# A change to a kernel

A Trainium2 kernel in Tile for eight cores. Each change is traced through the code before it is run; then its result is given, and at the end why.

## The inputs

From the reference program:

~~~python
D_MODEL = 2048
BATCH = 1
SEQ = 256
DEPTH = 1
CHUNK = 64
D_BRANCH = D_MODEL // 2
HEAD_DIM = 64
RWKV_HEADS = D_BRANCH // HEAD_DIM
ATTN_HEADS = D_BRANCH // HEAD_DIM
LORA_DECAY = 64
LORA_ICLR = 64
DECAY_SCALE = 0.606531
PAST_CHUNKS = 8
PAST = PAST_CHUNKS * CHUNK
BAND = (PAST_CHUNKS + 1) * CHUNK
REL_CLIP = 256
N_BRANCH = 2
NORM_EPS = 1e-6
GN_EPS = 64e-5
IN_SIZES = (D_BRANCH,) * 8 + (D_MODEL,) * 2
D_IN = sum(IN_SIZES)
kernel_name = "hybrid_rwkv7_chunkattn_gated_block"
_first_inputs = setup_float32
_narrow_inputs = setup_float32
~~~

The reference program's inputs, by name, type and shape, before any split over the cores:

~~~text
x: bfloat16 [1, 256, 2048]
pre_norm_g: bfloat16 [1, 2048]
post_norm_g: bfloat16 [1, 2048]
w_in: bfloat16 [1, 2048, 12288]
mu_rkv: bfloat16 [1, 3, 1024]
mu_wa: bfloat16 [1, 2, 2048]
w0: bfloat16 [1, 1024]
w1: bfloat16 [1, 2048, 64]
w2: bfloat16 [1, 64, 1024]
a0: bfloat16 [1, 1024]
a1: bfloat16 [1, 2048, 64]
a2: bfloat16 [1, 64, 1024]
k_k: bfloat16 [1, 1024]
k_a: bfloat16 [1, 1024]
r_k: bfloat16 [1, 16, 64]
ln_x_g: bfloat16 [1, 1024]
ln_x_b: bfloat16 [1, 1024]
rel_bias: bfloat16 [1, 16, 513]
w_branch_rwkv: bfloat16 [1, 1024, 2048]
w_branch_attn: bfloat16 [1, 1024, 2048]
b_merge: bfloat16 [1, 2, 2048]
w_out: bfloat16 [1, 2048, 2048]
~~~

## The kernel

This version passes the check below.

~~~python
from concourse import mybir
import concourse.bass as bass
BF = mybir.dt.bfloat16
F = mybir.dt.float32
A = mybir.AluOpType
AF = mybir.ActivationFunctionType
X = mybir.AxisListType.X
GROUPS = [list(range(8))]
DECAY = 0.606531
def input_shard_spec():
    a = ("core_a", "core_b", "hbm")
    return {
        "mu_rkv": (None, None, a),
        "w0": (None, a), "a0": (None, a), "k_k": (None, a), "k_a": (None, a),
        "ln_x_g": (None, a), "ln_x_b": (None, a),
        "w2": (None, None, a), "a2": (None, None, a),
        "r_k": (None, a, None), "rel_bias": (None, a, None),
        "w_branch_rwkv": (None, None, a), "w_branch_attn": (None, None, a),
        "b_merge": (None, None, a), "w_out": (None, None, a),
        "post_norm_g": (None, a),
    }
def kernel(tc, ins, outs):
    with tc.sbuf_pool(name="sb", bufs=1) as sb, tc.psum_pool(name="ps", bufs=1) as pp:
        with tc.manual_schedule(engines={mybir.EngineType.PE}):
            _body(tc, ins, outs, sb, pp)
def _body(tc, ins, outs, sb, pp):
    nc = tc.nc
    V, S, P, PE = nc.vector, nc.scalar, nc.gpsimd, nc.tensor
    out = outs[0]
    TAGS = {"w_r": "wr", "evr": "wr", "w_k": "wk", "eva": "wk",
            "w_qa": "wqa", "evo0": "wqa", "w_ka": "wka", "evo1": "wka"}
    def T(shape, dt, name):
        return sb.tile(shape, dt, name=name, tag=TAGS.get(name, name))
    BUFS = {"c": 2, "pj": 2, "at": 2, "inv": 2}
    def PS(tag, dt=F):
        return pp.tile([128, 512 if dt == F else 1024], dt, name=tag, tag=tag, bufs=BUFS[tag])
    def mm(o, l, r, start=True, stop=True, **k):
        PE.matmul(o, l, r, start=start, stop=stop, **k)
    gm = T([12, 512], BF, "gm")
    nc.scalar.dma_start(out=gm[0:4, :], in_=ins["pre_norm_g"][0].rearrange("(q c) -> q c", q=4))
    nc.scalar.dma_start(out=gm[4:12, :], in_=ins["mu_wa"][0].rearrange("b (q c) -> (b q) c", q=4))
    xv = ins["x"][0].rearrange("(t p) d -> p t d", p=128)
    xq = [T([128, 2, 512], BF, f"x{q}") for q in range(4)]
    w1a1 = T([128, 2, 16, 64], BF, "w1a1")
    def load_x(q):
        nc.sync.dma_start(out=xq[q][:], in_=xv[:, :, 512 * q:512 * q + 512])
    load_x(0)
    for b, n in enumerate(("w1", "a1")):
        nc.sync.dma_start(out=w1a1[:, b].rearrange("p (q i) c -> p q i c", q=4),
                          in_=ins[n][0].rearrange("(q p i) c -> p q i c", q=4, p=128))
    for q in (1, 2, 3):
        load_x(q)
    pid = nc.sync.partition_id()
    rows = T([32, 128], BF, "rows")
    w2a2 = T([128, 128], BF, "w2a2")
    tiny = [(w2a2[0:64, :], ins["w2"][0]), (w2a2[64:128, :], ins["a2"][0]), (rows[0:3, :], ins["mu_rkv"][0])]
    late = []
    for i, n in enumerate(["w0", "a0", "k_k", "k_a", "ln_x_g", "ln_x_b"]):
        (tiny if i < 2 else late).append((rows[3 + i:4 + i, :], ins[n][:, :]))
    late.append((rows[9:10, :], ins["r_k"].rearrange("o h n -> o (h n)")))
    late.append((rows[10:14, :], ins["b_merge"][0].rearrange("b (t p) -> (b t) p", p=128)))
    def load_tiny(n):
        for _ in range(n):
            o, i = tiny.pop(0)
            nc.sync.dma_start(out=o, in_=i)
    wv = ins["w_in"][0].rearrange("(q p i) c -> p q i c", q=4, p=128)
    wg = {}
    def load_w(name, j):
        wg[name] = T([128, 16, 128], BF, "w_" + name)
        for q in range(4):
            nc.sync.dma_start(out=wg[name][:, 4 * q:4 * q + 4], in_=wv[:, q, :, bass.ds(pid * 128 + j * 1024, 128)])
            if tiny:
                load_tiny(1)
    load_w("k", 1)
    load_w("v", 2)
    load_w("r", 0)
    load_w("qa", 4)
    load_w("ka", 5)
    load_w("zr", 3)
    wb = {}
    def load_m(n, j):
        wg[n] = T([128, 16, 256], BF, "w_" + n)
        for q in range(4):
            nc.sync.dma_start(out=wg[n][:, 4 * q:4 * q + 4], in_=wv[:, q, :, bass.ds(pid * 256 + 8192 + j * 2048, 256)])
    def load_b(n, key):
        wb[n] = T([128, 8, 256], BF, "wb_" + n)
        nc.sync.dma_start(out=wb[n][:], in_=ins[key][0].rearrange("(r p) c -> p r c", p=128))
    load_m("ma", 1)
    bw = T([128, 2, 384], BF, "bw")
    rb = ins["rel_bias"]
    for h in range(2):
        rbv = rb[0, h:h + 1, 1:2]
        nc.sync.dma_start(out=bw[:, h, :], in_=bass.AP(rbv.tensor, rbv.offset, [[1, 128], [1, 384]]))
    load_w("va", 6)
    load_w("za", 7)
    load_b("a", "w_branch_attn")
    load_m("mr", 0)
    load_b("r", "w_branch_rwkv")
    wo = T([128, 16, 256], BF, "wo")
    nc.sync.dma_start(out=wo[:], in_=ins["w_out"][0].rearrange("(k p) c -> p k c", p=128))
    gpb = T([128, 256], BF, "gpb")
    gpv = ins["post_norm_g"]
    nc.sync.dma_start(out=gpb[:], in_=gpv[0:1, :].to_broadcast([128, 256]))
    ones = T([128, 128], BF, "ones")
    ident = T([128, 128], BF, "ident")
    V.memset(ones[:], 1.0)
    P.affine_select(ident[:], ones[:], [[-1, 128]], A.is_equal, 0.0, base=0, channel_multiplier=1)
    I32 = mybir.dt.int32
    ti, si, xi = (T([128, 64], I32, n) for n in ("ti", "si", "xi"))
    P.iota(ti[:], [[1, 64]], base=0, channel_multiplier=0)
    P.iota(si[:], [[0, 64]], base=0, channel_multiplier=1)
    V.tensor_scalar(si[:], si[:], 63, None, A.bitwise_and)
    V.tensor_tensor(xi[:], ti[:], si[:], A.bitwise_xor)
    tf, sf, xf = (T([128, 64], F, n) for n in ("tf", "sf", "xf"))
    for o_, i_ in ((tf, ti), (sf, si), (xf, xi)):
        V.tensor_copy(o_[:], i_[:])
    mskT = T([128, 2, 64], BF, "mskT")
    V.tensor_tensor(mskT[:, 0, :], tf[:], sf[:], A.is_gt)
    V.tensor_tensor(mskT[:, 1, :], tf[:], sf[:], A.is_ge)
    V.tensor_tensor(xf[:], xf[:], mskT[:, 0, :], A.mult)
    for o, i in late:
        P.dma_start(out=o, in_=i)
    onesb = T([128, 512], BF, "onesb")
    V.memset(onesb[:], 1.0)
    onesf = T([128, 128], F, "onesf")
    V.memset(onesf[:], 1.0)
    identf = T([128, 128], F, "identf")
    V.tensor_copy(identf[:], ident[:])
    neghalf = T([128, 2], F, "neghalf")
    V.memset(neghalf[:], -0.5)
    bones = T([128, 128], BF, "bones")
    V.memset(bones[:], 0.0)
    V.memset(bones[0:64, 0:64], 1.0)
    V.memset(bones[64:128, 64:128], 1.0)
    hsel = T([128, 2], BF, "hsel")
    V.memset(hsel[:], 0.0)
    V.memset(hsel[0:64, 0:1], 1.0)
    V.memset(hsel[64:128, 1:2], 1.0)
    zeros = T([128, 128], BF, "zeros")
    V.memset(zeros[:], 0.0)
    cmat = T([128, 128], BF, "cmat")
    V.scalar_tensor_tensor(cmat[:], bones[:], -1.0 / 64, ident[:], A.mult, A.add)
    identc2 = T([128, 2, 64], BF, "identc2")
    for i in range(2):
        V.tensor_tensor(identc2[:, i], ident[:, 0:64], ident[:, 64:128], A.add)
    lev = [1, 2, 4, 8, 16, 32]
    lm = {}
    rst = T([128, 4, 65], F, "rst")
    V.memset(rst[:], 1.0)
    V.memset(rst[:, :, 0:1], 0.0)
    hT = T([128, 16, 256], BF, "hT")
    g32 = T([128, 4, 4], F, "g32")
    muwa = T([128, 2, 4, 4], BF, "muwa")
    ssq = T([128, 2, 4], F, "ssq")
    junk = T([128, 512], BF, "junk")
    junka = T([128, 512], BF, "junka")
    wd = T([128, 2, 16, 64], BF, "wd")
    lba = T([128, 257], BF, "lba")
    V.memset(lba[:, 0:1], 0.0)
    E = mybir.EngineType
    warm = T([128, 2], BF, "warm")
    S.activation(warm[:], ones[:, 0:2], AF.Tanh)
    with tc.manual_schedule(engines={E.PE, E.Activation, E.DVE}):
        wps = PS("pj")
        for _ in range(6):
            mm(wps[:, 0:512], ones[:], onesb[:])
        gps = PS("c", BF)
        gpv = gps[:, 0:48].rearrange("p (i n) -> p i n", i=4)
        for i in range(4):
            PE.transpose(gpv[:, i, :], gm[0:12, i::4], ident[0:12, 0:12])
        V.tensor_copy(g32[:], gpv[:, :, 0:4].rearrange("p i q -> p q i"))
        V.tensor_copy(muwa[:], gpv[:, :, 4:12].rearrange("p i (b q) -> p b q i", b=2))
        mu16 = muwa[:].rearrange("p b q i -> p b (q i)")
        def turn(q):
            tp = PS("c" if q % 2 else "at", BF)
            tpv = tp[:].rearrange("p (k t) -> p k t", k=4)
            for i in range(4):
                for j in range(2):
                    PE.transpose(tpv[:, i, 128 * j:128 * j + 128], xq[q][:, j, i::4], ident[:])
            na = 4 if q == 0 else 2
            for i in range(na):
                S.activation(hT[:, 4 * q + i, :], tpv[:, i, :], AF.Copy, scale=g32[:, q, i:i + 1])
            return tpv[:, na:4], na
        def turn_v(q, rest):
            tpv, na = rest
            V.tensor_tensor(hT[:, 4 * q + na:4 * q + 4, :], tpv,
                            g32[:, q, na:4].unsqueeze(2).to_broadcast([128, 4 - na, 256]), A.mult)
        def stat(e, q, j):
            xs_ = xq[q][:, j, :]
            if e is S:
                S.activation(junka[:], xs_, AF.Square, accum_out=ssq[:, j, q:q + 1])
            else:
                V.scalar_tensor_tensor(junk[:], xs_, 1.0, xs_, A.mult, A.mult, accum_out=ssq[:, j, q:q + 1])
        lp1, lp0 = PS("inv"), PS("inv")
        def lora(l, w, q):
            for k in range(4 * q, 4 * q + 4):
                for b in range(2):
                    mm(l[64 * b:64 * b + 64, 0:256], w[:, b, k, :], hT[:, k, :], start=(k == 0), stop=(k == 15))
        def warm_up(n):
            for _ in range(n):
                mm(wps[:, 0:512], ones[:], onesb[:])
        turn(0)
        warm_up(2)
        V.tensor_tensor(wd[:, 0], w1a1[:, 0], mu16[:, 0].unsqueeze(2).to_broadcast([128, 16, 64]), A.mult)
        P.tensor_tensor(wd[:, 1], w1a1[:, 1], mu16[:, 1].unsqueeze(2).to_broadcast([128, 16, 64]), A.mult)
        stat(V, 0, 0)
        turn_v(1, turn(1))
        stat(V, 0, 1)
        stat(V, 1, 0)
        lora(lp0, w1a1, 0)
        turn_v(2, turn(2))
        stat(V, 1, 1)
        stat(S, 2, 1)
        turn_v(3, turn(3))
        stat(V, 2, 0)
        stat(S, 3, 0)
        stat(S, 3, 1)
        lora(lp0, w1a1, 1)
        lora(lp1, wd, 0)
        lora(lp1, wd, 1)
        for q in (2, 3):
            lora(lp0, w1a1, q)
            lora(lp1, wd, q)
        rstd = T([128, 2], F, "rstd")
        V.tensor_reduce(rstd[:], ssq[:], X, A.add)
        V.tensor_scalar(rstd[:], rstd[:], 1.0 / 2048, 1e-6, A.mult, A.add)
        P.tensor_tensor(rstd[:], rstd[:], neghalf[:], A.pow)
        dg = T([128, 2, 128], F, "dg")
        for j in range(2):
            V.tensor_scalar(dg[:, j, :], identf[:], rstd[:, j:j + 1], None, A.mult)
    cb = {}
    for b in lev:
        cb[b] = T([128, 64], BF, f"cb{b}")
        P.tensor_scalar(cb[b][:], xf[:], float(b), None, A.is_ge)
    for b in lev:
        if b == 32:
            lm[b] = cb[b]
        else:
            lm[b] = T([128, 64], BF, f"lm{b}")
            P.tensor_tensor(lm[b][:], cb[b][:], cb[2 * b][:], A.subtract)
    rbc = T([128, 256], F, "rbc")
    def rbc_matmul():
        rps = PS("c")
        mm(rps[:, 0:256], onesf[:], dg[:].rearrange("p a b -> p (a b)"))
        S.activation(rbc[:], rps[:, 0:256], AF.Copy)
    queue = []
    def fill(n):
        while n > 0 and queue:
            try:
                n -= next(queue[0])
            except StopIteration:
                queue.pop(0)
    def drain():
        fill(1 << 20)
    def gproj(w, done, c0=0):
        ps = PS("pj")
        for k_ in range(16):
            mm(ps[:, 0:256], w[:, k_, c0:c0 + 128], hT[:, k_, :], start=(k_ == 0), stop=(k_ == 15))
            if k_ < 15:
                yield 1
        done(ps)
        yield 1
    raws, shf = {}, {}
    for n in "kvr":
        raws[n] = T([128, 257], F, "raw_" + n)
        V.memset(raws[n][:, 0:1], 0.0)
    def shifted(n):
        idx = "rkv".index(n)
        def done(ps):
            raw = raws[n]
            V.tensor_tensor(raw[:, 1:257], ps[:, 0:256], rbc[:], A.mult)
            tmp = T([128, 256], F, "tmp_" + n)
            S.activation(tmp[:], raw[:, 1:257], AF.Copy, scale=vec2[:, idx:idx + 1])
            shf[n] = T([128, 256], BF, "t_" + n)
            V.scalar_tensor_tensor(shf[n][:], raw[:, 0:256], MU(idx), tmp[:], A.mult, A.add)
        return gproj(wg[n], done)
    queue += [shifted("k")]
    fill(15)
    vps = PS("at", BF)
    PE.transpose(vps[:, 0:14], rows[0:14, :], ident[0:14, 0:14])
    vec = T([128, 14], F, "vec")
    V.tensor_copy(vec[:], vps[:, 0:14])
    MU = lambda i: vec[:, i:i + 1]
    KK, KA, LG, LB = vec[:, 5:6], vec[:, 6:7], vec[:, 7:8], vec[:, 8:9]
    vec2 = T([128, 10], F, "vec2")
    V.tensor_scalar(vec2[:, 0:3], vec[:, 0:3], -1.0, 1.0, A.mult, A.add)
    V.tensor_scalar(vec2[:, 3:5], vec[:, 3:5], 0.5, None, A.mult)
    V.tensor_scalar(vec2[:, 5:6], KA, 0.5, None, A.mult)
    V.tensor_scalar(vec2[:, 6:7], KA, -0.5, 1.0, A.mult, A.add)
    bmh = T([128, 4], F, "bmh")
    V.tensor_scalar(bmh[:], vec[:, 10:14], 0.5, None, A.mult)
    rkones = T([128, 128], BF, "rkones")
    V.tensor_scalar(rkones[:], bones[:], vec[:, 9:10], None, A.mult)
    rbc_matmul()
    lt = T([128, 256], BF, "lt")
    V.tensor_tensor(lba[:, 1:257], lp1[:, 0:256], rbc[:], A.mult)
    V.tensor_tensor(lt[:], lp0[:, 0:256], rbc[:], A.mult)
    V.tensor_tensor(lt[:], lt[:], lba[:, 0:256], A.add)
    V.tensor_tensor(lt[:], lt[:], lba[:, 1:257], A.subtract)
    lsb = T([64, 256], BF, "lsb")
    S.activation(lsb[:], lt[0:64, :], AF.Tanh)
    drain()
    k = shf["k"]
    queue += [shifted("v")]
    drain()
    v = shf["v"]
    l2 = PS("c"), PS("c")
    mm(l2[0][:, 0:256], w2a2[0:64, :], lsb[:])
    mm(l2[1][:, 0:256], w2a2[64:128, :], lt[64:128, :])
    tw = T([128, 256], F, "tw")
    ta = T([128, 256], BF, "ta")
    S.activation(tw[:], l2[0][:, 0:256], AF.Tanh, scale=0.5, bias=vec2[:, 3:4])
    S.activation(ta[:], l2[1][:, 0:256], AF.Tanh, scale=0.5, bias=vec2[:, 4:5])
    sq = T([128, 256], BF, "sq")
    S.activation(sq[:], k[:], AF.Square, scale=KK)
    kkr, kf, k2, bb = (T([128, 256], BF, n) for n in ("kkr", "kf", "k2", "bb"))
    V.tensor_scalar(kkr[:], k[:], KK, None, A.mult)
    queue += [shifted("r")]
    fill(8)
    sps = PS("at")
    for j in range(2):
        mm(sps[:, 2 * j:2 * j + 2], sq[:, 128 * j:128 * j + 128], hsel[:])
    nn = T([128, 4], F, "nn")
    V.tensor_scalar(nn[:], sps[:, 0:4], 1e-24, -2.0, A.max, A.mult)
    V.reciprocal(nn[:], nn[:])
    lw = T([128, 4, 65], F, "lw")
    V.memset(lw[:, :, 0:1], 0.0)
    V.tensor_scalar(lw[:, :, 1:65], tw[:].rearrange("p (c t) -> p c t", t=64), -DECAY / 2, -DECAY / 2, A.mult, A.add)
    L5 = T([128, 4, 65], F, "L5")
    fl = lambda t: t.rearrange("p c t -> p (c t)")
    V.tensor_tensor_scan(fl(L5[:]), fl(rst[:]), fl(lw[:]), 0.0, A.mult, A.add)
    c4 = lambda t: t.rearrange("p (c t) -> p c t", t=64)
    eP, eI, eV = (T([128, 256], BF, n) for n in ("eP", "eI", "eV"))
    PC = T([128, 4], F, "PC")
    S.activation(c4(eI[:]), L5[:, :, 1:65], AF.Exp, scale=-1.0)
    S.activation(c4(eV[:]), L5[:, :, 0:64], AF.Exp)
    V.tensor_scalar(kf[:], ta[:], vec2[:, 5:6], vec2[:, 6:7], A.mult, A.add)
    V.scalar_tensor_tensor(bb[:], ta[:], 1.0, kkr[:], A.add, A.mult)
    AR = T([128, 2, 256], BF, "AR")
    bt, kt, be, ke, rk = (T([128, 256], BF, n) for n in ("bt", "kt", "be", "ke", "rk"))
    V.tensor_tensor(bt[:], bb[:], eI[:], A.mult)
    V.tensor_tensor(AR[:, 0, :], kkr[:], eV[:], A.mult)
    qT, kT = T([128, 256], BF, "qT"), T([128, 256], BF, "kT")
    va = T([128, 2, 128], BF, "va")
    def done_q(ps):
        V.scalar_tensor_tensor(qT[:], ps[:, 0:256], 0.125, rbc[:], A.mult, A.mult)
    def done_k(ps):
        V.tensor_tensor(kT[:], ps[:, 0:256], rbc[:], A.mult)
    def gva():
        for j in range(2):
            ps = PS("pj")
            for kb in range(16):
                mm(ps[:, 0:128], hT[:, kb, 128 * j:128 * j + 128], wg["va"][:, kb, :], start=(kb == 0), stop=(kb == 15))
                if kb < 15:
                    yield 0.5
            S.activation(va[:, j, :], ps[:, 0:128], AF.Copy, scale=rstd[:, j:j + 1])
            yield 0.5
    sil = {}
    def gsilu(n):
        def done(ps):
            zs = T([128, 256], F, "zs_" + n)
            V.tensor_tensor(zs[:], ps[:, 0:256], rbc[:], A.mult)
            th = T([128, 256], F, "th_" + n)
            S.activation(th[:], zs[:], AF.Tanh, scale=0.5)
            sil[n] = T([128, 256], F, "sl_" + n)
            V.scalar_tensor_tensor(sil[n][:], th[:], 1.0, zs[:], A.add, A.mult)
        return gproj(wg[n], done)
    tg = {n: T([128, 2, 256], F, "tg" + n) for n in ("ma", "mr")}
    hg = T([128, 2, 256], F, "hg")
    def ggate(n, j):
        bi, js = (0 if n == "mr" else 1), slice(128 * j, 128 * j + 128)
        ps = PS("pj")
        pv = ps[:, 0:256].rearrange("p (c t) -> p c t", c=2)
        for ct in range(2):
            for k_ in range(16):
                mm(pv[:, ct, :], wg[n][:, k_, 128 * ct:128 * ct + 128], hT[:, k_, js], start=(k_ == 0), stop=(k_ == 15))
                if (ct, k_) != (1, 15):
                    yield 0.5
        g = T([128, 2, 128], F, f"g{n}{j}")
        V.tensor_tensor(g[:], pv, rbc[:, js].unsqueeze(1).to_broadcast([128, 2, 128]), A.mult)
        for ct in range(2):
            S.activation(tg[n][:, ct, js], g[:, ct], AF.Tanh, scale=0.5, bias=bmh[:, 2 * bi + ct:2 * bi + ct + 1])
        if n == "mr":
            V.tensor_scalar(hg[:, :, js], tg[n][:, :, js], 0.5, 0.5, A.mult, A.add)
        yield 0.5
    queue += [gproj(wg["qa"], done_q), gproj(wg["ka"], done_k), gsilu("zr"), ggate("ma", 0), ggate("ma", 1), gva(), gsilu("za"),
              ggate("mr", 0)]
    HF = [slice(0, 64), slice(64, 128)]
    def prod(l, i, tag="c"):
        pvs = []
        for h in range(2):
            ps = PS(tag)
            pv = ps[:, 0:128].rearrange("p (j t) -> p j t", j=2)
            for j in range(2):
                for f in range(2):
                    cs = slice(128 * j + 64 * f, 128 * j + 64 * f + 64)
                    mm(pv[HF[f], j, :], l[HF[h], cs], AR[HF[h], i, cs])
            pvs.append(pv)
        return pvs
    def evac(j, o, i):
        if j:
            S.activation(o, i, AF.Copy)
        else:
            V.tensor_copy(o, i)
    while "r" not in shf:
        fill(1)
    r = shf["r"]
    wps = PS("pj")
    def keep_warm(n):
        for _ in range(n):
            mm(wps[:, 0:256], ones[:], onesb[:, 0:256])
    keep_warm(4)
    pvs = prod(bt, 0)
    LabT = T([128, 2, 2, 64], BF, "LabT")
    for j in range(2):
        for h in range(2):
            n1 = nn[:, 2 * j + h:2 * j + h + 1]
            if j:
                S.activation(LabT[:, j, h, :], pvs[h][:, j, :], AF.Copy, scale=n1)
            else:
                V.tensor_scalar(LabT[:, j, h, :], pvs[h][:, j, :], n1, None, A.mult)
    LT = {}
    lab4 = LabT[:].rearrange("p j h t -> p (j h) t")
    TT1 = T([128, 2, 2, 64], BF, "TT1")
    for b in lev:
        LT[b] = T([128, 2, 2, 64], BF, f"LT{b}")
        V.tensor_tensor(LT[b][:].rearrange("p j h t -> p (j h) t"), lab4, lm[b][:].unsqueeze(1).to_broadcast([128, 4, 64]), A.mult)
        if b == 1:
            V.tensor_tensor(TT1[:].rearrange("p j h t -> p j (h t)"), LT[1][:].rearrange("p j h t -> p j (h t)"),
                            identc2[:].rearrange("p h t -> p (h t)").unsqueeze(1).to_broadcast([128, 2, 128]), A.add)
    S.activation(PC[:], L5[:, :, 64], AF.Exp)
    S.activation(c4(eP[:]), L5[:, :, 1:65], AF.Exp)
    V.tensor_tensor(k2[:], k[:], kf[:], A.mult)
    V.tensor_tensor(kt[:], k2[:], eI[:], A.mult)
    V.tensor_tensor(AR[:, 1, :], r[:], eP[:], A.mult)
    pcb = PC[:].unsqueeze(2).to_broadcast([128, 4, 64])
    P.tensor_tensor(c4(be[:]), c4(bt[:]), pcb, A.mult)
    P.tensor_tensor(c4(ke[:]), c4(kt[:]), pcb, A.mult)
    dps = {}
    for c in (1, 2):
        dps[c] = T([128, 128], BF, f"dp{c}")
        P.tensor_scalar(dps[c][:], ident[:], PC[:, c:c + 1], None, A.mult)
    P.tensor_tensor(rk[:], r[:], k2[:], A.mult)
    Wm, Bn, Kn, Vn = {}, {}, {}, {}
    LakT, LrbT, LrkT = (T([128, 2, 2, 64], BF, n) for n in ("LakT", "LrbT", "LrkT"))
    ms = lambda i: mskT[:, i, :].unsqueeze(1).to_broadcast([128, 2, 64])
    def side_lak():
        pvs = prod(kt, 0)
        for h in range(2):
            V.tensor_tensor(LakT[:, :, h, :], pvs[h], ms(0), A.mult)
    def side_nat(j):
        js = slice(128 * j, 128 * j + 128)
        tp = PS("c")
        mm(tp[:, 0:128], v[:, js], cmat[:])
        mm(tp[:, 128:256], AR[:, 0, js], ident[:])
        mm(tp[:, 256:384], ke[:, js], ident[:])
        mm(tp[:, 384:512], be[:, js], ident[:])
        W = T([128, 2, 128], BF, f"W{j}")
        kv = T([128, 2, 128], BF, f"kvn{j}")
        S.activation(kv[:, 1, :], tp[:, 0:128], AF.Copy)
        S.activation(W[:, :, 0:64], tp[:, 128:256].rearrange("p (h d) -> p h d", h=2), AF.Copy)
        V.tensor_copy(kv[:, 0, :], tp[:, 256:384])
        bn = T([128, 2, 64], BF, f"bn{j}")
        for h in range(2):
            V.tensor_scalar(bn[:, h, :], tp[:, 384 + 64 * h:448 + 64 * h], nn[:, 2 * j + h:2 * j + h + 1], None, A.mult)
        Kn[j], Vn[j] = kv[:, 0, :], kv[:, 1, :]
        Bn[j] = bn[:].rearrange("p h d -> p (h d)")
        Wm[j] = W
    def side_lv():
        for j in range(2):
            lv = PS("c")
            for h in range(2):
                for f in range(2):
                    mm(lv[HF[f], 64 * h:64 * h + 64], LakT[HF[f], j, h, :], Vn[j][HF[f], HF[h]])
            evac(j, Wm[j][:, :, 64:128], lv[:, 0:128].rearrange("p (h d) -> p h d", h=2))
    def side_lrb():
        pvs = prod(bt, 1)
        for j in range(2):
            for h in range(2):
                V.scalar_tensor_tensor(LrbT[:, j, h, :], pvs[h][:, j, :], nn[:, 2 * j + h:2 * j + h + 1], mskT[:, 1, :], A.mult, A.mult)
    def side_lrk():
        pvs = prod(kt, 1)
        for h in range(2):
            V.tensor_tensor(LrkT[:, :, h, :], pvs[h], ms(1), A.mult)
    bv = T([128, 256], F, "bv")
    def side_bonus():
        bps = PS("at")
        mm(bps[:, 0:256], rkones[:], rk[:])
        V.tensor_tensor(bv[:], bps[:, 0:256], v[:], A.mult)
    sides = [side_lak, lambda: side_nat(0), lambda: side_nat(1), side_lv, side_lrb, side_lrk, side_bonus]
    def side():
        if sides:
            sides.pop(0)()
    fill(10)
    Tc, TTc = {}, {}
    for j in range(2):
        ps = PS("inv")
        for h in range(2):
            for f in range(2):
                mm(ps[HF[f], 64 * h:64 * h + 64], TT1[HF[f], j, h, :], identc2[HF[f], 0, :])
        t1 = T([128, 2, 64], BF, f"T1_{j}")
        evac(j, t1[:], ps[:, 0:128].rearrange("p (h t) -> p h t", h=2))
        Tc[j], TTc[j] = t1[:], TT1[:, j]
    for b in lev[1:]:
        last = b == lev[-1]
        xs, xp = {}, {}
        for j in range(2):
            xp[j] = PS("inv")
            mm(xp[j][:, 0:128], ident[:], identc2[:].rearrange("p h t -> p (h t)"), stop=False)
        fill(3)
        for j in range(2):
            for h in range(2):
                for f in range(2):
                    mm(xp[j][HF[f], 64 * h:64 * h + 64], LT[b][HF[f], j, h, :], Tc[j][HF[f], h, :], start=False, stop=(h == 1))
            xs[j] = T([128, 2, 64], BF, f"X{b}_{j}")
            evac(j, xs[j][:], xp[j][:, 0:128].rearrange("p (h t) -> p h t", h=2))
        fill(4)
        if b > 2:
            side()
        for j in range(2):
            tps = PS("inv")
            for h in range(2):
                for f in range(2):
                    mm(tps[HF[f], 128 + 64 * h:192 + 64 * h], xs[j][HF[f], h, :], TTc[j][HF[f], h, :])
            if not last:
                for h in range(2):
                    for f in range(2):
                        mm(tps[HF[f], 64 * h:64 * h + 64], TTc[j][HF[f], h, :], xs[j][HF[f], h, :])
            tt = T([128, 2, 2, 64], BF, f"TTn{b}_{j}")
            if last:
                evac(j, tt[:, 1], tps[:, 128:256].rearrange("p (h t) -> p h t", h=2))
            else:
                evac(j, tt[:], tps[:, 0:256].rearrange("p (a h t) -> p a h t", a=2, h=2))
            Tc[j], TTc[j] = tt[:, 0], tt[:, 1]
        fill(2)
        if b > 2:
            side()
    PT = T([128, 2, 2, 256], BF, "PT")
    bias, prb = {}, {}
    for h in range(2):
        for j in range(2):
            n = 128 * (j + 1)
            bt_ = T([128, n], BF, f"bias{h}{j}")
            hi = 255 + 128 * j
            P.tensor_copy(bt_[:], bw[:, h, hi - n + 1:hi + 1][:, ::-1])
            P.memset(bt_[0:64, n - 64:n], -1e30)
            bias[h, j] = bt_
    def score(h, j):
        hs, n = HF[h], 128 * (j + 1)
        sp = PS("at")
        mm(sp[:, 0:n], ident[:], bias[h, j][:], stop=False)
        mm(sp[:, 0:n], qT[hs, 128 * j:128 * j + 128], kT[hs, 0:n], start=False)
        mx = T([128, 1], F, f"mx{h}{j}")
        V.tensor_reduce(mx[:], sp[:, 0:n], X, A.max, negate=True)
        pr = T([128, n], BF, f"pr{h}{j}")
        rsum = T([128, 1], F, f"rsum{h}{j}")
        S.activation(pr[:], sp[:, 0:n], AF.Exp, bias=mx[:], accum_out=rsum[:])
        V.reciprocal(rsum[:], rsum[:])
        pn = T([128, n], BF, f"pn{h}{j}")
        V.tensor_scalar(pn[:], pr[:], rsum[:], None, A.mult)
        prb[h, j] = pn
    def flip(h, j):
        n = 128 * (j + 1)
        tp = PS("inv", BF)
        for kt_ in range(j + 1):
            PE.transpose(tp[:, 128 * kt_:128 * kt_ + 128], prb[h, j][:, 128 * kt_:128 * kt_ + 128], ident[:])
        evac(j, PT[:, h, 0:j + 1, 128 * j:128 * j + 128], tp[:, 0:n].rearrange("p (k q) -> p k q", q=128))
    fill(3)
    G, H, ZT = {}, {}, {}
    flat = lambda t: t.rearrange("p h d -> p (h d)")
    for j in range(2):
        ps = PS("inv")
        for h in range(2):
            for f in range(2):
                mm(ps[HF[f], 128 * h:128 * h + 128], TTc[j][HF[f], h, :], Wm[j][HF[f], h, :])
        gh = T([128, 2, 2, 64], BF, f"GH{j}")
        evac(j, gh[:].rearrange("p a h d -> p h a d"), ps[:, 0:256].rearrange("p (h a d) -> p h a d", h=2, a=2))
        G[j], H[j] = gh[:, 0], gh[:, 1]
    while sides:
        side()
    fill(2)
    MT, St, sps_ = {}, {}, {}
    MTv = {}
    def m_t(c):
        j, rs = c // 2, HF[c % 2]
        ps = PS("inv")
        mm(ps[:, 0:128], ident[:], dps[c][:], stop=False)
        mm(ps[:, 0:128], flat(G[j][rs]), Bn[j][rs], start=False)
        MT[c] = T([128, 128], BF, f"MT{c}")
        V.tensor_tensor(MT[c][:], ps[:, 0:128], bones[:], A.mult)
    def s_local(c):
        j, rs = c // 2, HF[c % 2]
        sps_[c] = PS("c")
        mm(sps_[c][:, 0:128], Bn[j][rs], flat(H[j][rs]), stop=False)
        mm(sps_[c][:, 0:128], Kn[j][rs], Vn[j][rs], start=False, stop=(c == 0))
    def s_step(c):
        if c > 0:
            mm(sps_[c][:, 0:128], MT[c][:], St[c][:], start=False)
        St[c + 1] = T([128, 128], BF, f"St{c + 1}")
        V.tensor_tensor(St[c + 1][:], sps_[c][:, 0:128], bones[:], A.mult)
    def z_t(j):
        z = T([128, 128], BF, f"ZT{j}")
        for f in range(2):
            zp = PS("inv")
            mm(zp[:, 0:64], ident[:], AR[:, 1, 128 * j + 64 * f:128 * j + 64 * f + 64], stop=False)
            for h in range(2):
                mm(zp[HF[h], 0:64], G[j][HF[f], h, :], LrbT[HF[f], j, h, :], start=False, stop=True)
            S.activation(z[:, HF[f]], zp[:, 0:64], AF.Copy)
        ZT[j] = z
    score(0, 0)
    score(0, 1)
    s_local(0)
    s_step(0)
    m_t(1)
    s_local(1)
    m_t(2)
    fill(3)
    s_step(1)
    z_t(0)
    s_local(2)
    flip(0, 0)
    score(1, 0)
    fill(2)
    s_step(2)
    z_t(1)
    flip(0, 1)
    score(1, 1)
    fill(2)
    yr = T([128, 256], BF, "yr")
    yps = {}
    for j in range(2):
        yp = PS("c")
        yps[j] = yp
        mm(yp[:, 0:128], zeros[:], ident[:], stop=False)
        for f in range(2):
            for h in range(2):
                o = yp[HF[f], HF[h]]
                mm(o, LrkT[HF[f], j, h, :], Vn[j][HF[f], HF[h]], start=False, stop=False)
                mm(o, LrbT[HF[f], j, h, :], H[j][HF[f], h, :], start=False, stop=(j == 0 and f == 0 and h == 1))
        for f in range(2):
            c = 2 * j + f
            if c > 0:
                mm(yp[HF[f], 0:128], ZT[j][:, HF[f]], St[c][:], start=False)
    gss = T([128, 2, 2], F, "gss")
    ysq = T([128, 2, 2, 64], BF, "ysq")
    for j in range(2):
        for h in range(2):
            S.activation(ysq[:, j, h, :], yps[j][:, HF[h]], AF.Square, scale=0.125, accum_out=gss[:, j, h:h + 1])
    g4 = gss[:].rearrange("p j h -> p (j h)")
    V.tensor_scalar(g4, g4, 64e-5, None, A.add)
    P.tensor_tensor(g4, g4, neghalf[:, 0:1].to_broadcast([128, 4]), A.pow)
    yns = {}
    for j in range(2):
        yns[j] = T([128, 128], BF, f"yn{j}")
        V.tensor_scalar(yns[j][:, 0:64], yps[j][:, 0:64], gss[:, j, 0:1], None, A.mult)
        S.activation(yns[j][:, 64:128], yps[j][:, 64:128], AF.Copy, scale=gss[:, j, 1:2])
    fill(8)
    gs = T([128, 256], F, "gs")
    for j in range(2):
        js = slice(128 * j, 128 * j + 128)
        ytp = PS("inv", BF)
        PE.transpose(ytp[:, 0:128], yns[j][:], ident[:])
        if j == 0:
            while "zr" not in sil:
                fill(1)
            zr = sil["zr"]
            V.scalar_tensor_tensor(bv[:], bv[:], LB, zr[:], A.add, A.mult)
            V.tensor_scalar(gs[:], zr[:], LG, None, A.mult)
        t1 = T([128, 128], F, f"t1{j}")
        V.tensor_tensor(t1[:], ytp[:, 0:128], gs[:, js], A.mult)
        V.tensor_tensor(yr[:, js], t1[:], bv[:, js], A.add)
    evr = T([128, 8, 256], BF, "evr")
    _bcast(tc, evr, yr[:], "R p t -> S p R t", "r")
    flip(1, 0)
    flip(1, 1)
    while "za" not in sil:
        fill(1)
    fill(4)
    za = sil["za"]
    op_ = PS("at")
    for h in range(2):
        hs = HF[h]
        mm(op_[hs, 0:256], va[:, 0, hs], PT[:, h, 0, :], stop=False)
        mm(op_[hs, 128:256], va[:, 1, hs], PT[:, h, 1, 128:256], start=False)
    ya = T([128, 256], BF, "ya")
    V.scalar_tensor_tensor(ya[:], op_[:, 0:256], 0.5, za[:], A.mult, A.mult)
    eva = T([128, 8, 256], BF, "eva")
    _bcast(tc, eva, ya[:], "R p t -> S p R t", "a")
    ua = T([128, 2, 256], F, "ua")
    evms = {}
    def branch(n, ev, j):
        ps = PS("c")
        pv = ps[:, 0:256].rearrange("p (c t) -> p c t", c=2)
        for ct in range(2):
            for R in range(8):
                mm(pv[:, ct, :], wb[n][:, R, 128 * ct:128 * ct + 128], ev[:, R, 128 * j:128 * j + 128], start=(R == 0), stop=(R == 7))
        return pv
    for j in range(2):
        js = slice(128 * j, 128 * j + 128)
        drain()
        if j == 0:
            queue += [ggate("mr", 1)]
        V.scalar_tensor_tensor(ua[:, :, js], tg["ma"][:, :, js], 1.0, branch("a", eva, j), A.add, A.mult)
        ur = T([128, 2, 128], F, f"ur{j}")
        V.tensor_tensor(ur[:], branch("r", evr, j), hg[:, :, js], A.mult)
        mg = T([128, 2, 128], BF, f"mg{j}")
        V.tensor_tensor(mg[:], ur[:], ua[:, :, js], A.add)
        evms[j] = T([128, 8, 2, 128], BF, f"evm{j}")
        _bcast(tc, evms[j], mg[:], "R p c t -> S p R c t", f"m{j}")
    for j in range(2):
        evm = evms[j]
        wps = PS("c")
        for _ in range(6):
            mm(wps[:, 0:256], ones[:], onesb[:, 0:256])
        om = T([128, 258], BF, f"om{j}")
        ps = PS("at")
        for q in range(16):
            mm(ps[:, 0:256], evm[:, q // 2, q % 2, :], wo[:, q, :], start=(q == 0), stop=(q == 15))
        jk = T([128, 256], BF, f"jk{j}")
        sc = T([128, 1], F, f"sc{j}")
        S.activation(jk[:], ps[:, 0:256], AF.Square, scale=0.5, accum_out=sc[:])
        V.scalar_tensor_tensor(om[:, 0:256], ps[:, 0:256], 0.5, gpb[:], A.mult, A.mult)
        V.tensor_copy(om[:, 256:257], sc[:])
        V.tensor_tensor(om[:, 257:258], sc[:], om[:, 256:257], A.subtract)
        evo = T([128, 8, 258], BF, f"evo{j}")
        _bcast(tc, evo, om[:], "R p c -> S p R c", f"o{j}")
        tot = T([128, 1], F, f"tot{j}")
        V.tensor_reduce(tot[:], evo[:, :, 256:258], mybir.AxisListType.XY, A.add)
        V.tensor_scalar(tot[:], tot[:], 1.0 / 2048, 1e-6, A.mult, A.add)
        P.tensor_tensor(tot[:], tot[:], neghalf[:, 0:1], A.pow)
        for q in range(4):
            res = T([128, 2, 256], BF, f"res{j}{q}")
            if q % 2 == 0:
                V.tensor_scalar(res[:], evo[:, 2 * q:2 * q + 2, 0:256], tot[:], None, A.mult)
            else:
                S.activation(res[:], evo[:, 2 * q:2 * q + 2, 0:256], AF.Copy, scale=tot[:])
            fr = res[:].rearrange("p r c -> p (r c)")
            V.tensor_tensor(fr, fr, xq[q][:, j, :], A.add)
            (nc.sync if q % 2 == 0 else nc.scalar).dma_start(out=out[0, 128 * j:128 * j + 128, 512 * q:512 * q + 512], in_=fr)
def _bcast(tc, dst, src, pat, stream):
    with tc.collective(replica_groups=GROUPS, shared_outs=[dst[:]], sems=1, stream=stream) as cc:
        (s,) = cc.sems
        inc = cc.remote_dma_broadcast_einops(dst[:], src, remote_sem=s, repeat=pat)
        cc.wait_inc(s, inc, acquire=[dst[:]])
~~~

## The check

Each version is built for the chip and then run in the instruction-level simulator with its race detector on. The run must end, and the outputs must be finite and agree with the reference within bounds. A version can fail by a data race, a semaphore race, a deadlock, NaN or inf, wrong values, a read of memory that it has not written, or a refusal by the build. The simulator fills memory that was never written with NaN and refuses most reads of bytes that still belong to an earlier tile. Tile gives a tile its slot at its first write; tiles of one tag take their slots in the order in which the code first writes them, while other ready work may be reordered; a deadlock over slots is found when the kernel is built.

## Change 1, to the kernel above

~~~diff
--- before.py
+++ after.py
@@ -59,18 +59,14 @@
         (tiny if i < 2 else late).append((rows[3 + i:4 + i, :], ins[n][:, :]))
     late.append((rows[9:10, :], ins["r_k"].rearrange("o h n -> o (h n)")))
     late.append((rows[10:14, :], ins["b_merge"][0].rearrange("b (t p) -> (b t) p", p=128)))
-    def load_tiny(n):
-        for _ in range(n):
-            o, i = tiny.pop(0)
-            nc.sync.dma_start(out=o, in_=i)
+    for o, i in tiny:
+        nc.scalar.dma_start(out=o, in_=i)
     wv = ins["w_in"][0].rearrange("(q p i) c -> p q i c", q=4, p=128)
     wg = {}
     def load_w(name, j):
         wg[name] = T([128, 16, 128], BF, "w_" + name)
         for q in range(4):
             nc.sync.dma_start(out=wg[name][:, 4 * q:4 * q + 4], in_=wv[:, q, :, bass.ds(pid * 128 + j * 1024, 128)])
-            if tiny:
-                load_tiny(1)
     load_w("k", 1)
     load_w("v", 2)
     load_w("r", 0)
@@ -85,7 +81,6 @@
     def load_b(n, key):
         wb[n] = T([128, 8, 256], BF, "wb_" + n)
         nc.sync.dma_start(out=wb[n][:], in_=ins[key][0].rearrange("(r p) c -> p r c", p=128))
-    load_m("ma", 1)
     bw = T([128, 2, 384], BF, "bw")
     rb = ins["rel_bias"]
     for h in range(2):
@@ -93,6 +88,7 @@
         nc.sync.dma_start(out=bw[:, h, :], in_=bass.AP(rbv.tensor, rbv.offset, [[1, 128], [1, 384]]))
     load_w("va", 6)
     load_w("za", 7)
+    load_m("ma", 1)
     load_b("a", "w_branch_attn")
     load_m("mr", 0)
     load_b("r", "w_branch_rwkv")
@@ -172,19 +168,17 @@
         V.tensor_copy(muwa[:], gpv[:, :, 4:12].rearrange("p i (b q) -> p b q i", b=2))
         mu16 = muwa[:].rearrange("p b q i -> p b (q i)")
         def turn(q):
-            tp = PS("c" if q % 2 else "at", BF)
-            tpv = tp[:].rearrange("p (k t) -> p k t", k=4)
+            tps = PS("c", BF), PS("at", BF)
             for i in range(4):
+                tpv = tps[i // 2][:, 0:512].rearrange("p (k t) -> p k t", k=2)
                 for j in range(2):
-                    PE.transpose(tpv[:, i, 128 * j:128 * j + 128], xq[q][:, j, i::4], ident[:])
-            na = 4 if q == 0 else 2
-            for i in range(na):
-                S.activation(hT[:, 4 * q + i, :], tpv[:, i, :], AF.Copy, scale=g32[:, q, i:i + 1])
-            return tpv[:, na:4], na
-        def turn_v(q, rest):
-            tpv, na = rest
-            V.tensor_tensor(hT[:, 4 * q + na:4 * q + 4, :], tpv,
-                            g32[:, q, na:4].unsqueeze(2).to_broadcast([128, 4 - na, 256]), A.mult)
+                    PE.transpose(tpv[:, i % 2, 128 * j:128 * j + 128], xq[q][:, j, i::4], ident[:])
+            return [t[:, 0:512].rearrange("p (k t) -> p k t", k=2) for t in tps]
+        def turn_s(q, tp):
+            for i in range(2):
+                S.activation(hT[:, 4 * q + i, :], tp[0][:, i, :], AF.Copy, scale=g32[:, q, i:i + 1])
+        def turn_v(q, tp):
+            V.tensor_tensor(hT[:, 4 * q + 2:4 * q + 4, :], tp[1], g32[:, q, 2:4].unsqueeze(2).to_broadcast([128, 2, 256]), A.mult)
         def stat(e, q, j):
             xs_ = xq[q][:, j, :]
             if e is S:
@@ -199,24 +193,32 @@
         def warm_up(n):
             for _ in range(n):
                 mm(wps[:, 0:512], ones[:], onesb[:])
-        turn(0)
+        t0 = turn(0)
         warm_up(2)
+        stat(S, 0, 0)
+        turn_s(0, t0)
         V.tensor_tensor(wd[:, 0], w1a1[:, 0], mu16[:, 0].unsqueeze(2).to_broadcast([128, 16, 64]), A.mult)
         P.tensor_tensor(wd[:, 1], w1a1[:, 1], mu16[:, 1].unsqueeze(2).to_broadcast([128, 16, 64]), A.mult)
-        stat(V, 0, 0)
-        turn_v(1, turn(1))
-        stat(V, 0, 1)
-        stat(V, 1, 0)
+        turn_v(0, t0)
+        t1 = turn(1)
+        stat(S, 0, 1)
+        turn_s(1, t1)
+        turn_v(1, t1)
+        stat(S, 1, 0)
+        stat(V, 1, 1)
         lora(lp0, w1a1, 0)
-        turn_v(2, turn(2))
-        stat(V, 1, 1)
+        t2 = turn(2)
+        turn_s(2, t2)
+        turn_v(2, t2)
+        lora(lp1, wd, 0)
+        t3 = turn(3)
+        turn_s(3, t3)
+        turn_v(3, t3)
+        stat(V, 2, 0)
         stat(S, 2, 1)
-        turn_v(3, turn(3))
-        stat(V, 2, 0)
-        stat(S, 3, 0)
+        stat(V, 3, 0)
         stat(S, 3, 1)
         lora(lp0, w1a1, 1)
-        lora(lp1, wd, 0)
         lora(lp1, wd, 1)
         for q in (2, 3):
             lora(lp0, w1a1, q)
@@ -274,8 +276,6 @@
             shf[n] = T([128, 256], BF, "t_" + n)
             V.scalar_tensor_tensor(shf[n][:], raw[:, 0:256], MU(idx), tmp[:], A.mult, A.add)
         return gproj(wg[n], done)
-    queue += [shifted("k")]
-    fill(15)
     vps = PS("at", BF)
     PE.transpose(vps[:, 0:14], rows[0:14, :], ident[0:14, 0:14])
     vec = T([128, 14], F, "vec")
@@ -292,6 +292,7 @@
     rkones = T([128, 128], BF, "rkones")
     V.tensor_scalar(rkones[:], bones[:], vec[:, 9:10], None, A.mult)
     rbc_matmul()
+    queue += [shifted("k"), shifted("v"), shifted("r")]
     lt = T([128, 256], BF, "lt")
     V.tensor_tensor(lba[:, 1:257], lp1[:, 0:256], rbc[:], A.mult)
     V.tensor_tensor(lt[:], lp0[:, 0:256], rbc[:], A.mult)
@@ -299,11 +300,7 @@
     V.tensor_tensor(lt[:], lt[:], lba[:, 1:257], A.subtract)
     lsb = T([64, 256], BF, "lsb")
     S.activation(lsb[:], lt[0:64, :], AF.Tanh)
-    drain()
-    k = shf["k"]
-    queue += [shifted("v")]
-    drain()
-    v = shf["v"]
+    fill(10)
     l2 = PS("c"), PS("c")
     mm(l2[0][:, 0:256], w2a2[0:64, :], lsb[:])
     mm(l2[1][:, 0:256], w2a2[64:128, :], lt[64:128, :])
@@ -311,18 +308,6 @@
     ta = T([128, 256], BF, "ta")
     S.activation(tw[:], l2[0][:, 0:256], AF.Tanh, scale=0.5, bias=vec2[:, 3:4])
     S.activation(ta[:], l2[1][:, 0:256], AF.Tanh, scale=0.5, bias=vec2[:, 4:5])
-    sq = T([128, 256], BF, "sq")
-    S.activation(sq[:], k[:], AF.Square, scale=KK)
-    kkr, kf, k2, bb = (T([128, 256], BF, n) for n in ("kkr", "kf", "k2", "bb"))
-    V.tensor_scalar(kkr[:], k[:], KK, None, A.mult)
-    queue += [shifted("r")]
-    fill(8)
-    sps = PS("at")
-    for j in range(2):
-        mm(sps[:, 2 * j:2 * j + 2], sq[:, 128 * j:128 * j + 128], hsel[:])
-    nn = T([128, 4], F, "nn")
-    V.tensor_scalar(nn[:], sps[:, 0:4], 1e-24, -2.0, A.max, A.mult)
-    V.reciprocal(nn[:], nn[:])
     lw = T([128, 4, 65], F, "lw")
     V.memset(lw[:, :, 0:1], 0.0)
     V.tensor_scalar(lw[:, :, 1:65], tw[:].rearrange("p (c t) -> p c t", t=64), -DECAY / 2, -DECAY / 2, A.mult, A.add)
@@ -334,12 +319,24 @@
     PC = T([128, 4], F, "PC")
     S.activation(c4(eI[:]), L5[:, :, 1:65], AF.Exp, scale=-1.0)
     S.activation(c4(eV[:]), L5[:, :, 0:64], AF.Exp)
-    V.tensor_scalar(kf[:], ta[:], vec2[:, 5:6], vec2[:, 6:7], A.mult, A.add)
+    fill(6)
+    k = shf["k"]
+    sq = T([128, 256], BF, "sq")
+    S.activation(sq[:], k[:], AF.Square, scale=KK)
+    kkr, kf, k2, bb = (T([128, 256], BF, n) for n in ("kkr", "kf", "k2", "bb"))
+    V.tensor_scalar(kkr[:], k[:], KK, None, A.mult)
     V.scalar_tensor_tensor(bb[:], ta[:], 1.0, kkr[:], A.add, A.mult)
     AR = T([128, 2, 256], BF, "AR")
     bt, kt, be, ke, rk = (T([128, 256], BF, n) for n in ("bt", "kt", "be", "ke", "rk"))
     V.tensor_tensor(bt[:], bb[:], eI[:], A.mult)
     V.tensor_tensor(AR[:, 0, :], kkr[:], eV[:], A.mult)
+    fill(11)
+    sps = PS("at")
+    for j in range(2):
+        mm(sps[:, 2 * j:2 * j + 2], sq[:, 128 * j:128 * j + 128], hsel[:])
+    nn = T([128, 4], F, "nn")
+    V.tensor_scalar(nn[:], sps[:, 0:4], 1e-24, -2.0, A.max, A.mult)
+    V.reciprocal(nn[:], nn[:])
     qT, kT = T([128, 256], BF, "qT"), T([128, 256], BF, "kT")
     va = T([128, 2, 128], BF, "va")
     def done_q(ps):
@@ -383,8 +380,8 @@
         if n == "mr":
             V.tensor_scalar(hg[:, :, js], tg[n][:, :, js], 0.5, 0.5, A.mult, A.add)
         yield 0.5
-    queue += [gproj(wg["qa"], done_q), gproj(wg["ka"], done_k), gsilu("zr"), ggate("ma", 0), ggate("ma", 1), gva(), gsilu("za"),
-              ggate("mr", 0)]
+    queue += [gproj(wg["qa"], done_q), gproj(wg["ka"], done_k), gva(), gsilu("zr"), gsilu("za"), ggate("ma", 0), ggate("ma", 1),
+              ggate("mr", 0), ggate("mr", 1)]
     HF = [slice(0, 64), slice(64, 128)]
     def prod(l, i, tag="c"):
         pvs = []
@@ -402,14 +399,7 @@
             S.activation(o, i, AF.Copy)
         else:
             V.tensor_copy(o, i)
-    while "r" not in shf:
-        fill(1)
-    r = shf["r"]
-    wps = PS("pj")
-    def keep_warm(n):
-        for _ in range(n):
-            mm(wps[:, 0:256], ones[:], onesb[:, 0:256])
-    keep_warm(4)
+    fill(2)
     pvs = prod(bt, 0)
     LabT = T([128, 2, 2, 64], BF, "LabT")
     for j in range(2):
@@ -424,12 +414,32 @@
     TT1 = T([128, 2, 2, 64], BF, "TT1")
     for b in lev:
         LT[b] = T([128, 2, 2, 64], BF, f"LT{b}")
-        V.tensor_tensor(LT[b][:].rearrange("p j h t -> p (j h) t"), lab4, lm[b][:].unsqueeze(1).to_broadcast([128, 4, 64]), A.mult)
-        if b == 1:
-            V.tensor_tensor(TT1[:].rearrange("p j h t -> p j (h t)"), LT[1][:].rearrange("p j h t -> p j (h t)"),
-                            identc2[:].rearrange("p h t -> p (h t)").unsqueeze(1).to_broadcast([128, 2, 128]), A.add)
+    L4 = lambda b: LT[b][:].rearrange("p j h t -> p (j h) t")
+    lmb = lambda b: lm[b][:].unsqueeze(1).to_broadcast([128, 4, 64])
+    V.tensor_tensor(L4(1), lab4, lmb(1), A.mult)
+    V.tensor_tensor(TT1[:].rearrange("p j h t -> p j (h t)"), LT[1][:].rearrange("p j h t -> p j (h t)"),
+                    identc2[:].rearrange("p h t -> p (h t)").unsqueeze(1).to_broadcast([128, 2, 128]), A.add)
+    V.tensor_tensor(L4(2), lab4, lmb(2), A.mult)
+    for b in lev[2:]:
+        P.tensor_tensor(L4(b), lab4, lmb(b), A.mult)
     S.activation(PC[:], L5[:, :, 64], AF.Exp)
     S.activation(c4(eP[:]), L5[:, :, 1:65], AF.Exp)
+    fill(4)
+    Tc, TTc = {}, {}
+    for j in range(2):
+        ps = PS("inv")
+        for h in range(2):
+            for f in range(2):
+                mm(ps[HF[f], 64 * h:64 * h + 64], TT1[HF[f], j, h, :], identc2[HF[f], 0, :])
+        t1 = T([128, 2, 64], BF, f"T1_{j}")
+        evac(j, t1[:], ps[:, 0:128].rearrange("p (h t) -> p h t", h=2))
+        Tc[j], TTc[j] = t1[:], TT1[:, j]
+    fill(2)
+    while "r" not in shf:
+        fill(1)
+    r = shf["r"]
+    v = shf["v"]
+    V.tensor_scalar(kf[:], ta[:], vec2[:, 5:6], vec2[:, 6:7], A.mult, A.add)
     V.tensor_tensor(k2[:], k[:], kf[:], A.mult)
     V.tensor_tensor(kt[:], k2[:], eI[:], A.mult)
     V.tensor_tensor(AR[:, 1, :], r[:], eP[:], A.mult)
@@ -459,10 +469,10 @@
         kv = T([128, 2, 128], BF, f"kvn{j}")
         S.activation(kv[:, 1, :], tp[:, 0:128], AF.Copy)
         S.activation(W[:, :, 0:64], tp[:, 128:256].rearrange("p (h d) -> p h d", h=2), AF.Copy)
-        V.tensor_copy(kv[:, 0, :], tp[:, 256:384])
+        S.activation(kv[:, 0, :], tp[:, 256:384], AF.Copy)
         bn = T([128, 2, 64], BF, f"bn{j}")
         for h in range(2):
-            V.tensor_scalar(bn[:, h, :], tp[:, 384 + 64 * h:448 + 64 * h], nn[:, 2 * j + h:2 * j + h + 1], None, A.mult)
+            S.activation(bn[:, h, :], tp[:, 384 + 64 * h:448 + 64 * h], AF.Copy, scale=nn[:, 2 * j + h:2 * j + h + 1])
         Kn[j], Vn[j] = kv[:, 0, :], kv[:, 1, :]
         Bn[j] = bn[:].rearrange("p h d -> p (h d)")
         Wm[j] = W
@@ -487,36 +497,26 @@
         bps = PS("at")
         mm(bps[:, 0:256], rkones[:], rk[:])
         V.tensor_tensor(bv[:], bps[:, 0:256], v[:], A.mult)
-    sides = [side_lak, lambda: side_nat(0), lambda: side_nat(1), side_lv, side_lrb, side_lrk, side_bonus]
-    def side():
-        if sides:
-            sides.pop(0)()
-    fill(10)
-    Tc, TTc = {}, {}
-    for j in range(2):
-        ps = PS("inv")
-        for h in range(2):
-            for f in range(2):
-                mm(ps[HF[f], 64 * h:64 * h + 64], TT1[HF[f], j, h, :], identc2[HF[f], 0, :])
-        t1 = T([128, 2, 64], BF, f"T1_{j}")
-        evac(j, t1[:], ps[:, 0:128].rearrange("p (h t) -> p h t", h=2))
-        Tc[j], TTc[j] = t1[:], TT1[:, j]
+    gap = {(4, 0): (side_lak, 1), (8, 0): (lambda: side_nat(0), 0), (16, 0): (lambda: side_nat(1), 0), (16, 1): (side_lv, 1),
+           (32, 0): (side_lrb, 1), (32, 1): (side_lrk, 1)}
+    def between(b, i):
+        f, n = gap.get((b, i), (None, 2))
+        if f:
+            f()
+        fill(n)
     for b in lev[1:]:
         last = b == lev[-1]
         xs, xp = {}, {}
         for j in range(2):
             xp[j] = PS("inv")
             mm(xp[j][:, 0:128], ident[:], identc2[:].rearrange("p h t -> p (h t)"), stop=False)
-        fill(3)
         for j in range(2):
             for h in range(2):
                 for f in range(2):
                     mm(xp[j][HF[f], 64 * h:64 * h + 64], LT[b][HF[f], j, h, :], Tc[j][HF[f], h, :], start=False, stop=(h == 1))
             xs[j] = T([128, 2, 64], BF, f"X{b}_{j}")
             evac(j, xs[j][:], xp[j][:, 0:128].rearrange("p (h t) -> p h t", h=2))
-        fill(4)
-        if b > 2:
-            side()
+        between(b, 0)
         for j in range(2):
             tps = PS("inv")
             for h in range(2):
@@ -532,9 +532,7 @@
             else:
                 evac(j, tt[:], tps[:, 0:256].rearrange("p (a h t) -> p a h t", a=2, h=2))
             Tc[j], TTc[j] = tt[:, 0], tt[:, 1]
-        fill(2)
-        if b > 2:
-            side()
+        between(b, 1)
     PT = T([128, 2, 2, 256], BF, "PT")
     bias, prb = {}, {}
     for h in range(2):
@@ -576,9 +574,8 @@
         gh = T([128, 2, 2, 64], BF, f"GH{j}")
         evac(j, gh[:].rearrange("p a h d -> p h a d"), ps[:, 0:256].rearrange("p (h a d) -> p h a d", h=2, a=2))
         G[j], H[j] = gh[:, 0], gh[:, 1]
-    while sides:
-        side()
-    fill(2)
+    side_bonus()
+    fill(1)
     MT, St, sps_ = {}, {}, {}
     MTv = {}
     def m_t(c):
@@ -698,8 +695,6 @@
     for j in range(2):
         js = slice(128 * j, 128 * j + 128)
         drain()
-        if j == 0:
-            queue += [ggate("mr", 1)]
         V.scalar_tensor_tensor(ua[:, :, js], tg["ma"][:, :, js], 1.0, branch("a", eva, j), A.add, A.mult)
         ur = T([128, 2, 128], F, f"ur{j}")
         V.tensor_tensor(ur[:], branch("r", evr, j), hg[:, :, js], A.mult)
~~~

### Trace

**Step 1. Hunks in order.**
- `tiny` DMAs move from `nc.sync`, interleaved with `load_w`, to `nc.scalar` in one loop. They touch `w2a2` and `rows[0:5]`.
- `load_m("ma", 1)` moves behind `load_w("za", 7)`.
- `turn` now uses two PSUM tiles per call, tags `c` and `at`. Its evacuation is split into `turn_s` (ScalarE) and `turn_v` (VectorE), and `stat` and `lora` calls are reordered.
- `shifted("k")` and its `fill(15)` leave the front. All three `shifted` generators are queued after `rbc_matmul()`.
- The `drain()` calls go; `fill(10)`, `fill(6)` and `fill(11)` come in. `sq`, `kkr`, `bb`, `nn` and `kf` move.
- The main queue order becomes qa, ka, gva, zr, za, ma0, ma1, mr0, mr1.
- `keep_warm` and its `pj` tile go. `LT` for levels 4 to 32 moves to GpSimd.
- The T1 step moves ahead of `r`. `side_nat` evacuates on ScalarE.
- `gap`/`between` replace `sides` and the loop's fills. `side_bonus()` and `fill(1)` stand before the state chain.
- The late `ggate("mr", 1)` is queued earlier.

**Step 2. Loads.** `rows[0:3]`, `rows[3:4]`, `rows[4:5]` and both halves of `w2a2` are still written, by `nc.scalar.dma_start(out=o, in_=i)`. This precedes `PE.transpose(vps[:, 0:14], rows[0:14, :], ...)` in the trace, and each DMA is a tracked write. No transpose DMA is involved, so issue from ScalarE is ordinary. `wg["ma"]` is still loaded before `ggate` is built.

**Step 3. `turn` and its banks.** Do two live tiles per call exhaust tags with two buffers? Tag `c` is written in the order gps, t0, t1, t2, t3; tag `at` in the order t0, t1, t2, t3. PE reaches t2 after t1, and its slots need the t0 reads `turn_s(0, t0)` and `turn_v(0, t0)`. Those stand earlier on their engines and need only t0, `g32` and earlier work. The same holds for t3 against t1. Each half occupies 512 bf16, or 1024 bytes, within a 2 KiB bank. No cycle appears.

**Step 4. `ssq` and `lora` coverage.** The `stat` calls cover (q,j) = (0,0), (0,1), (1,0), (1,1), (2,0), (2,1), (3,0), (3,1), so all eight columns are written. `lora(lp0, w1a1, 0)` follows both `turn_s(0)` and `turn_v(0)`, which write hT blocks 0 to 3. `lp1` runs q = 0, 1, 2, 3 in order, so `start=(k == 0)` still comes first. The two `b` groups lie on partitions 0–63 and 64–127, different quadrants, and the Trainium skill's PSUM page makes `has_written` clearing a matter of bank × quadrant. Complete.

**Step 5. How `fill` counts.** `gproj` yields 1 after each of matmuls 0 to 14. The sixteenth `next` issues matmul 15, calls `done(ps)` and yields 1. A `StopIteration` pops the generator without reducing `n`. So one projection costs exactly 16 units, and its destination is written at unit 16.

**Step 6. k, v and r.** `fill(10)` plus `fill(6)` gives 16 units, so `shf["k"]` exists at `k = shf["k"]`. `fill(11)` takes v to 11, `fill(2)` to 13. `fill(4)` uses 3 units to finish v and 1 on r. `fill(2)` takes r to 3. `while "r" not in shf: fill(1)` then stops exactly at r's unit 16. `shf["v"]` is present by then. `kf`, `k2`, `kt` and `AR[:, 1, :]` follow their inputs.

**Step 7. LT on GpSimd.** `P.tensor_tensor(L4(b), lab4, lmb(b), A.mult)` has SBUF bf16 operands only, so the rule that GpSimd cannot touch PSUM is untouched. `lm[b]` is written earlier for every level, with `lm[32]` being `cb[32]`. `LT[2]` stays on VectorE. Each is written in the trace before its loop use.

**Step 8. The gaps' side work.** `side_lak` is at (4,0), `side_nat(0)` at (8,0), `side_nat(1)` at (16,0), `side_lv` at (16,1). `side_lv` therefore finds `LakT`, `Vn[0]`, `Vn[1]` and both `Wm`. `side_lrb` and `side_lrk` come at level 32, before `z_t` and the y products. In `side_nat` the scale `nn[:, 2 * j + h:...]` is an fp32 [128,1] operand written before `prod(bt, 0)`'s evacuation. These orders hold.

**Step 9. Are qT and kT complete at the first `score`?** After r, the queue holds the exhausted r and then qa, ka and the rest. Units from `between`:
- b=2: 2 + 2 = 4.
- b=4: (4,0) gives 1, (4,1) the default 2; total 7.
- b=8: 0 + 2; total 9.
- b=16: 0 + 1; total 10.
- b=32: 1 + 1; total 12.

The unchanged `fill(3)` before `G, H, ZT = {}, {}, {}` makes 15. `side_bonus()` and then `fill(1)` make 16. The definitions of `m_t`, `s_local`, `s_step` and `z_t` issue nothing. The next call is `score(0, 0)`.

Sixteen units complete exactly qa: `done_q` writes `qT` on the last one. The ka generator has not been started, so `done_k` with `V.tensor_tensor(kT[:], ps[:, 0:256], rbc[:], A.mult)` has not been traced.

**Step 10. Does any other line write kT or force ka?** `kT` is created once and written only in `done_k`. `score` holds no guard of the form `while ... fill(1)`; it goes straight to `mm(sp[:, 0:n], qT[hs, ...], kT[hs, 0:n], start=False)`. Both `score(0, 0)` and `score(0, 1)` are issued before the next `fill(3)`. Before the change, `fill(10)`, five levels of 3 + 4 + 2, then 3 and 2 gave 60 units, enough for both projections' 32. The new total is short by a whole projection. A dependency tracker sees the read with no earlier writer, and PE order is fixed by the manual schedule.

Even after the later `fill(3)` and two `fill(2)`s, ka reaches only 5 at `score(1, 0)` minus the one still ahead of it, so that call reads it early too. Correction: the first `fill(3)` gives 3, `score(1, 0)` comes then, and the next `fill(2)` gives 5 before `score(1, 1)`. All four score calls precede kT's write.

**Step 11. Remaining.** `mr` 1 queued early is emptied by `drain()` before use of `hg`, and the `za` loop orders gva before the `va` read.

**Step 12. Weighing.** The only fault found is certain on every schedule: `score(0, 0)` consumes `kT` 16 units before its sole writer is traced. The forecast is a read of never-written memory, reported at that access; NaN in the scores would be only its consequence.

Verdict before the run: it reads memory that it has not written, or goes out of bounds (chance of passing: 3 in 100).

### Result

The version read memory that it had not written, or went out of bounds.

~~~text
concourse.bass_interp.WorkerFailure: Worker process crashed during simulation: 1 (exit code 1), 2 (exit code 1), 3 (exit code 1), 4 (exit code 1), 5 (exit code 1), 6 (exit code 1), 7 (exit code 1), 8 (exit code 1)
Worker 1 raised RuntimeError: Attempt to read data for sbuf tensor kT_532 (id: 103) accessed memory that's uninitialized
(The other workers' errors are in this exception's `raised`, and on stderr.)
~~~

## Trying a fix

Steps 9 and 10 found this fault: tensor `kT_532` (id 103), reported uninitialized by worker 1, is the `kT` that `score(0, 0)` reads after 16 queue units. Its writer `done_k` runs on unit 32. The last `fill` before the scores must supply the missing 16.

~~~diff
--- before.py
+++ after.py
@@ -576,5 +576,5 @@
         G[j], H[j] = gh[:, 0], gh[:, 1]
     side_bonus()
-    fill(1)
+    fill(17)
     MT, St, sps_ = {}, {}, {}
     MTv = {}
~~~

The gaps give 12 units and `fill(3)` gives 15, so `fill(17)` reaches 32: `qa` and `ka` both end, and `done_k` is traced before any score. Later, `zr` and `za` are guarded by loops, `gva` stands ahead of them, and `drain()` finishes the gates. The two `pj` banks are used as before and no tile is added. What remains is a fault in the late phases that this read hid. Chance of passing: 88 in 100.

The patched version passed the check.

The run confirms that 32 units before the first score are enough, and that no later fault was hidden in the simulator; it was not run on a chip. The patch cures the fault, since `done_k` is traced before every `score`. The cause's "The last `fill` before the scores must supply the missing 16" is too strong: larger counts in `gap`, or a guard loop before `score(0, 0)`, would serve too. All of ka now stands in one block before the first score, and the order still rests on a count.

## Why change 1 failed

The rule, from the code, is that `fill(n)` only counts units and guarantees no particular result; Tile orders a read behind a writer only if the writer is traced first. In the kernel before change 1 nothing but the count, 60 units against 32, protected `kT`. A chip would be harmed too: by the code the matmul would use whatever bytes the slot held, giving wrong scores (not run).

The trace in hindsight. The forecast was right, and by the real cause. Steps 9 and 10 decided it: 16 units complete qa only, and no other line writes `kT` or forces ka. Recounting gives the same totals.

One false statement stands in step 10: "ka reaches only 5 at `score(1, 0)`". ka stands at 3 there and reaches 5 at `score(1, 1)`, with the second `fill(2)` coming after both; the step's own correction gives the 3 and the 5.

The first result did not test the later places in step 11, since that run stopped first. The patched version passed with those lines unchanged, which bears them out in the simulator.

To carry over. When a change cuts or reorders counted `fill(n)` calls that drive queued generators, total the units before each consumer and check that the generator writing its operand has finished, or that a guard forces it.
